# A change to a kernel

A Trainium2 kernel in Tile. Each change is traced through the code before it is run; then its result is given, and at the end why.

## The inputs

From the reference program:

~~~python
D_MODEL = 1024
BATCH = 1
SEQ = 256
DEPTH = 1
N_MIXERS = 3
GRID_W = 64
DEEPNORM_ALPHA = (2 * DEPTH) ** 0.25
DEEPNORM_BETA = (8 * DEPTH) ** -0.25
LN_EPS = 1e-5
GLA_HEADS = 4
GLA_KEY_DIM = D_MODEL // 2
GLA_VAL_DIM = D_MODEL
GLA_HEAD_K = GLA_KEY_DIM // GLA_HEADS
GLA_HEAD_V = GLA_VAL_DIM // GLA_HEADS
GLA_GATE_RANK = 16
GLA_TAU = 16.0
GLA_CHUNK = 64
GLA_NORM_EPS = 1e-6
GLA_IN_WIDTH = 2 * GLA_KEY_DIM + 2 * GLA_VAL_DIM + 2 * GLA_GATE_RANK
HYENA_ORDER = 2
HYENA_POS_EMB = 33
HYENA_FILTER_HIDDEN = 64
HYENA_DECAY_TARGET = 1e-2
HYENA_FAST_DECAY = 0.3
HYENA_SLOW_DECAY = 1.5
HYENA_WINDOW_SHIFT = 0.05
HYENA_FILTER_INIT = 0.05
NA_HEAD_DIM = 32
NA_HEADS = D_MODEL // NA_HEAD_DIM
NA_WIN_ROWS = 8
NA_WIN_COLS = 16
NA_QUERY_COLS = 16
NA_BAND_COLS = NA_WIN_COLS + NA_QUERY_COLS
N_EXPERTS = 32
TOP_K = 4
MOE_D_FF = D_MODEL
SWIGLU_ALPHA = 1.702
SWIGLU_LIMIT = 7.0
N_GLA_LAYERS = len(range(0, DEPTH, N_MIXERS))
N_NA_LAYERS = len(range(2, DEPTH, N_MIXERS))
~~~

The reference program's inputs, by name, type and shape:

~~~text
x: float32 [1, 256, 1024]
ln1_g: float32 [1, 1024]
ln1_b: float32 [1, 1024]
ln2_g: float32 [1, 1024]
ln2_b: float32 [1, 1024]
gla_w_in: float32 [1, 1024, 3104]
gla_gate_w2: float32 [1, 2, 16, 512]
gla_gate_b: float32 [1, 2, 512]
gla_norm_g: float32 [1, 256]
gla_w_out: float32 [1, 1024, 1024]
hy_w_in: float32 [0, 1024, 3072]
hy_b_in: float32 [0, 3072]
hy_conv_w: float32 [0, 3, 3072]
hy_conv_b: float32 [0, 3072]
hy_ffn_w1: float32 [0, 33, 64]
hy_ffn_b1: float32 [0, 64]
hy_sin_freq: float32 [0, 2, 64]
hy_ffn_w2: float32 [0, 64, 64]
hy_ffn_b2: float32 [0, 64]
hy_ffn_w3: float32 [0, 64, 4096]
hy_filt_bias: float32 [0, 2, 1024]
hy_w_out: float32 [0, 1024, 1024]
hy_b_out: float32 [0, 1024]
na_w_in: float32 [0, 1024, 3072]
na_b_in: float32 [0, 3072]
na_rpb: float32 [0, 32, 15, 31]
na_w_out: float32 [0, 1024, 1024]
na_b_out: float32 [0, 1024]
moe_router_w: float32 [1, 1024, 32]
moe_router_b: float32 [1, 32]
moe_w_gu: float32 [1, 32, 1024, 2048]
moe_b_gu: float32 [1, 32, 2048]
moe_w_down: float32 [1, 32, 1024, 1024]
moe_b_down: float32 [1, 32, 1024]
~~~

## The kernel

This version passes the check below.

~~~python
import concourse.bass as bass
import concourse.tile as tile
from concourse import mybir
from concourse._compat import with_exitstack
F32 = mybir.dt.float32
BF = mybir.dt.bfloat16
F32R = mybir.dt.float32r
I32 = mybir.dt.int32
U32 = mybir.dt.uint32
U8 = mybir.dt.uint8
AF = mybir.ActivationFunctionType
OP = mybir.AluOpType
AX = mybir.AxisListType
L, D, P = 256, 1024, 128
H, DK, DV = 4, 128, 256
NE, TOPK, CAP = 32, 4, 64
WIN = 3104
ALPHA = 2.0 ** 0.25
NSLOT = 23
NCH = 12
@with_exitstack
def encoder_kernel(ctx, tc, x, ln1_g, ln1_b, ln2_g, ln2_b, w_in, gate_w2, gate_b, norm_g, w_out,
                   router_w, router_b, w_gu, b_gu, w_down, b_down, out):
    nc = tc.nc
    dve, act, pe, pool, sync = nc.vector, nc.scalar, nc.tensor, nc.gpsimd, nc.sync
    ring = ctx.enter_context(tc.tile_pool(name="ring", bufs=1))
    fixed = ctx.enter_context(tc.tile_pool(name="fixed", bufs=1))
    work = ctx.enter_context(tc.tile_pool(name="work", bufs=2))
    psum = ctx.enter_context(tc.tile_pool(name="psum", bufs=1, space=bass.MemoryType.PSUM))
    dpool = ctx.enter_context(tc.tile_pool(name="dpool", bufs=1, space=bass.MemoryType.DRAM))
    ctx.enter_context(tc.manual_schedule())
    def slot(i, name, shape=(P, 2048), dt=F32):
        return ring.tile(list(shape), dt, name=name, tag=f"s{i}")
    def keep(shape, name, dt=F32, tag=None):
        return fixed.tile(list(shape), dt, name=name, **({"tag": tag} if tag else {}))
    def bank(i, name, shape=(P, 512), dt=F32):
        return psum.tile(list(shape), dt, name=name, tag=f"b{i}")
    def dram(t, off, ap):
        return bass.AP(tensor=t.tensor, offset=t.offset + off, ap=ap)
    def mm(o, l, r, start, stop):
        pe.matmul(o, l, r, start=start, stop=stop, skip_group_check=True)
    def mm3(o, lh, ll, rh, rl, start, stop):
        mm(o, lh, rh, start, False)
        mm(o, lh, rl, False, False)
        mm(o, ll, rh, False, stop)
    def cleave(src, hi, lo, eng):
        act.activation(hi, src, AF.Copy)
        eng.tensor_sub(lo, src, hi.bitcast(F32))
    def cleave_w(src, sh, sl, name, eng):
        hi, lo = (slot(i, name + p, (P, 2, 1024), F32R) for i, p in ((sh, "h"), (sl, "l")))
        cleave(src, hi, lo, eng)
        return hi, lo
    def copy(i, o, a):
        if i:
            act.activation(o, a, AF.Copy)
        else:
            dve.tensor_copy(o, a)
    order = [3, 18, 20, 6, 11, 7, 9, 4, 19, 13, 14, 21, 22, 2, 15, 5, 17, 12, 8, 16, 10, 1, 0]
    chunks = {}
    nload = [0]
    def weight(s, name, e, c, last=False):
        if last and c >= 8:
            t = slot(s, name, (P, 4, 512))
            h, j = divmod(c - 8, 2)
            n = 1 + (c == 11)
            for i in range(n):
                m = 4 // n
                sync.dma_start(t[:, i * m:(i + 1) * m, :],
                               dram(w_down, e * D * D + (j * 4 + i * m) * P * D + h * 512,
                                    [[D, P], [P * D, m], [1, 512]]))
            return t
        if c < 8:
            t = slot(s, name, (P, 2 * D))
            src = dram(w_gu, 0, [[2 * D, P], [1, 2 * D]])
            o = c * P * 2 * D
            big = D * 2 * D
        else:
            t = slot(s, name, (P, 2, D))
            src = dram(w_down, 0, [[D, P], [P * D, 2], [1, D]])
            o = (c - 8) * 2 * P * D
            big = D * D
        src = bass.AP(tensor=src.tensor, offset=src.offset + o + e * big, ap=[list(a) for a in src.ap])
        sync.dma_start(t, src)
        return t
    def next_slot():
        order.append(order.pop(0))
        return order[-1]
    late = {}
    def load_next():
        i = nload[0]
        if i == NCH * (NE - 5) and "ln2" not in late:
            if "rows" in late:
                late["ln2"] = slot(order.pop(0), "ln2", (P, 2, D))
                return
            late["rows"] = rows = slot(order.pop(0), "rows", (2, D))
            act.dma_start(rows[0:1], dram(ln2_g, 0, [[D, 1], [1, D]]))
            act.dma_start(rows[1:2], dram(ln2_b, 0, [[D, 1], [1, D]]))
        elif i < NCH * NE:
            chunks[i] = weight(next_slot(), f"w{i}", i // NCH, i % NCH, i // NCH == NE - 1)
            nload[0] += 1
    xs = slot(0, "xs", (P, 2, D))
    for t in range(2):
        for c in range(2):
            sync.dma_start(xs[:, t, c * 512:(c + 1) * 512], dram(x, t * P * D + c * 512, [[D, P], [1, 512]]))
    mis = slot(1, "mis")
    wgl = mis[:, 0:256].rearrange("p (k c) -> p k c", k=8)
    rw = mis[:, 256:512].rearrange("p (k c) -> p k c", k=8)
    ngb = mis[:, 768:1024]
    glow = mis[:33, 1024:1280]
    rbb = mis[:, 1536:1568]
    sum10 = mis[:, 1632:1696]
    lnT = keep((P, 16), "lnT")
    lnr = mis[:16, 1712:1840]
    sync.dma_start(wgl, dram(w_in, 3072, [[WIN, P], [P * WIN, 8], [1, 32]]))
    wgf = keep((P, 256), "wgf")
    wg = wgf.rearrange("p (k c) -> p k c", k=8)
    gT = wgf[:NE, :]
    c10 = keep((P, 2 * NE), "c10")
    sg = keep((P, 3, D), "sg", tag="xp")
    w2p = sg[:33, 2, :].rearrange("p (d c) -> p d c", d=2)
    pool.memset(w2p, 0.0)
    pool.memset(glow[32:33], 1.0)
    for d in range(2):
        act.dma_start(w2p[d * 16:(d + 1) * 16, d, :], dram(gate_w2, d * 16 * 512, [[512, 16], [1, 512]]))
    act.dma_start(w2p[32:33], dram(gate_b, 0, [[1024, 1], [512, 2], [1, 512]]))
    def load_in(ss, col, name):
        ts = []
        for c in range(4):
            t = slot(ss[c], f"{name}{c}", (P, 2, 1024))
            sync.dma_start(t, dram(w_in, 2 * c * P * WIN + col, [[WIN, P], [P * WIN, 2], [1, 1024]]))
            ts.append(t)
        return ts
    wqk = load_in((2, 3, 4, 5), 0, "wqk")
    sync.dma_start(ngb, dram(norm_g, 0, [[0, P], [1, DV]]))
    sync.dma_start(rw, dram(router_w, 0, [[NE, P], [P * NE, 8], [1, NE]]))
    sync.dma_start(rbb, dram(router_b, 0, [[0, P], [1, NE]]))
    sync.dma_start(lnr[0:8], dram(ln1_g, 0, [[P, 8], [1, P]]))
    sync.dma_start(lnr[8:16], dram(ln1_b, 0, [[P, 8], [1, P]]))
    wv = load_in((6, 7, 8, 9), 1024, "wv")
    ints = slot(19, "ints", (P, 10, P), I32)
    ji, jp, xor = (ints[:, i, :] for i in range(3))
    pool.iota(ji, pattern=[[1, P]], base=0, channel_multiplier=0)
    pool.iota(jp, pattern=[[0, P]], base=0, channel_multiplier=1)
    ident = keep((P, P), "ident")
    dve.tensor_tensor(ident, ji, jp, op=OP.is_equal)
    dve.tensor_tensor(xor, ji, jp, op=OP.bitwise_xor)
    alphai = work.tile([P, P], F32, name="alphai", tag="w")
    dve.tensor_scalar(alphai, ident, ALPHA, None, op0=OP.mult)
    tri = keep((P, P), "tri", BF)
    dve.tensor_tensor(tri, jp, ji, op=OP.is_lt)
    masks = keep((P, 7, P), "masks", U8, tag="wT")
    for i in range(7):
        mk = ints[:, 3 + i, :]
        dve.tensor_scalar(mk, xor, 1 << i, None, op0=OP.bitwise_and)
        pool.tensor_copy(masks[:, i, :], mk)
    ones = keep((P, P), "ones", BF)
    pool.memset(ones, 1.0)
    onesf = keep((P, P), "onesf")
    pool.memset(onesf, 1.0)
    iota32 = keep((P, NE), "iota32", U32)
    pool.iota(iota32, pattern=[[1, NE]], base=0, channel_multiplier=0)
    slots2 = keep((P, 2, CAP), "slots2")
    pool.iota(slots2, pattern=[[0, 2], [1, CAP]], base=1, channel_multiplier=0,
              allow_small_or_imprecise_dtypes=True)
    sel = keep((96, NE), "sel", BF)
    for r in range(3):
        dve.tensor_copy(sel[r * 32:(r + 1) * 32, :], ident[r * 32:(r + 1) * 32, r * 32:(r + 1) * 32])
    eps = keep((P, 2), "eps")
    pool.memset(eps[:, 0:1], 1e-6)
    pool.memset(eps[:, 1:2], 1e-5)
    dummy = keep((P, 1), "dummy")
    def preload(f):
        act.activation(dummy, eps[:, 0:1], f)
    wgs = slot(21, "wgs", (P, 2, 8, 32), F32R)
    wgs = (wgs[:, 0], wgs[:, 1])
    xT = (slot(10, "xTh", (P, 8, L), F32R), slot(22, "xTl", (P, 8, L), F32R))
    n = 0
    for t in range(2):
        for kk in range(2):
            pb = bank(n % 4, "pxT")
            for k in range(4):
                pe.transpose(pb[:, k * P:(k + 1) * P], xs[:, t, (kk * 4 + k) * P:(kk * 4 + k + 1) * P], ident)
            hi, lo = (v[:, kk * 4:kk * 4 + 4, t * P:(t + 1) * P] for v in xT)
            cleave(pb.rearrange("p (k t) -> p k t", k=4), hi, lo, dve)
            n += 1
            if n == 1:
                cleave(wgl, wgs[0], wgs[1], pool)
    pg = bank(4, "pglow")
    for k in range(8):
        mm3(pg[:32, :L], wgs[0][:, k, :], wgs[1][:, k, :], xT[0][:, k, :], xT[1][:, k, :], k == 0, k == 7)
    dve.tensor_copy(glow[:32], pg[:32, :L])
    wqk[0] = cleave_w(wqk[0], 16, 19, "wqk0", pool)
    A = slot(11, "A", (P, 2, H, L))
    na = slot(12, "na", (P, 4, 512))
    av = A.rearrange("p d (a h) t -> p (d a) (h t)", a=2)
    def gate_logits():
        for i in range(4):
            d, hh = divmod(i, 2)
            pb = bank(i, "plog")
            for h in range(2):
                hd = hh * 2 + h
                mm(pb[:, h * L:(h + 1) * L], w2p[:, d, hd * DK:(hd + 1) * DK], glow, True, True)
            dve.tensor_scalar(av[:, i, :], pb, 0.0, None, op0=OP.min)
            dve.scalar_tensor_tensor(na[:, i, :], av[:, i, :], 2.0, pb, op0=OP.mult, op1=OP.subtract)
        wqk[1] = cleave_w(wqk[1], 17, 2, "wqk1", dve)
        for i in range(4):
            act.activation(na[:, i, :], na[:, i, :], AF.Exp)
            if i == 1:
                wqk[2] = cleave_w(wqk[2], 18, 3, "wqk2", pool)
        wqk[3] = cleave_w(wqk[3], 20, 4, "wqk3", dve)
        for i in range(4):
            act.activation(na[:, i, :], na[:, i, :], AF.Ln, bias=1.0)
            dve.tensor_sub(av[:, i, :], av[:, i, :], na[:, i, :])
        for i in range(4):
            act.activation(av[:, i, :], av[:, i, :], AF.Exp, scale=1.0 / 16.0)
    QT = slot(13, "QT", (P, 2, H, L))
    KT = slot(14, "KT", (P, 2, H, L))
    KQ = slot(15, "KQ", (P, 2, H, L))
    scale = DK ** -0.5
    gate_logits()
    pqk = [bank(4 + h, "pqk") for h in range(H)]
    for c in range(4):
        hi, lo = wqk[c]
        for h in range(H):
            for j in range(2):
                cs = slice(j * 512 + h * DK, j * 512 + (h + 1) * DK)
                for kk in range(2):
                    k = 2 * c + kk
                    mm3(pqk[h][:, j * L:(j + 1) * L], hi[:, kk, cs], lo[:, kk, cs], xT[0][:, k, :], xT[1][:, k, :],
                        j == 0 and k == 0, k == 7)
        if c == 1:
            pt = bank(0, "plnT")
            pe.transpose(pt[:, :16], lnr, ident[:16, :16])
            dve.tensor_copy(lnT, pt[:, :16])
            dve.tensor_mul(wg, rw, lnT[:, 0:8][:, :, None].to_broadcast([P, 8, NE]))
            dve.tensor_reduce(sum10[:, :NE], wg.rearrange("p k e -> p e k"), axis=AX.X, op=OP.add)
            dve.tensor_mul(rw, rw, lnT[:, 8:16][:, :, None].to_broadcast([P, 8, NE]))
            dve.tensor_reduce(sum10[:, NE:], rw.rearrange("p k e -> p e k"), axis=AX.X, op=OP.add)
        if c == 2:
            pt = bank(1, "pc10")
            mm(pt[:, :64], onesf, sum10, True, True)
            dve.tensor_copy(c10, pt[:, :64])
            dve.tensor_add(c10[:, NE:], c10[:, NE:], rbb)
    steps = []
    def step(eng):
        i = len(steps)
        t = slot((16, 5, 17)[i % 3], f"step{i}", (P, 2, 1024), F32R)
        cleave((wv + wog)[i // 2][:, i % 2, :], t[:, 0], t[:, 1], eng)
        steps.append(t)
    wog = []
    step(dve)
    step(dve)
    for h in range(H):
        pb = pqk[h]
        act.activation(KQ[:, 1, h, :], pb[:, :L], AF.Copy, scale=scale)
        act.activation(KQ[:, 0, h, :], pb[:, L:], AF.Copy)
        dve.tensor_copy(KT[:, 0, h, :], pb[:, L:])
        pool.tensor_copy(KT[:, 1, h, :], KQ[:, 0, h, :])
        for j, d in ((0, 1), (1, 0)):
            dve.tensor_mul(QT[:, j, h, :], KQ[:, 1, h, :], A[:, d, h, :])
    step(dve)
    wog = load_in((19, 21, 2, 12), 2048, "wog")
    bg = slot(4, "bg", (96, 2 * D))
    bp = keep((96, 2 * D), "bp", BF)
    for r in range(3):
        sync.dma_start(bg[r * 32:(r + 1) * 32, :], dram(b_gu, 0, [[2 * D, NE], [1, 2 * D]]))
    for _ in range(4):
        load_next()
    bias_rows = [slice(64, 96), slice(32, 64), slice(64, 96)]
    def bias_sub(i):
        q = bias_rows[i]
        pool.tensor_sub(bg[q], bg[q], bp[q])
    def bias_copy(i):
        q = bias_rows[i]
        act.activation(bp[q], bg[q], AF.Copy)
    vob = (0, 1, 6, 7)
    pvo = {}
    def proj(i):
        k = i % 8
        hi, lo = steps[i][:, 0], steps[i][:, 1]
        for b in range(4):
            t, nn = divmod(b, 2)
            cs = slice(nn * 512, (nn + 1) * 512)
            ts = slice(t * P, (t + 1) * P)
            if k == 0:
                pvo[b] = bank(vob[b], "pvo")
            pb = pvo[b]
            mm3(pb, xT[0][:, k, ts], xT[1][:, k, ts], hi[:, cs], lo[:, cs], k == 0, k == 7)
            if i == 7:
                act.activation(vv[0][:, t, cs], pb, AF.Copy)
            elif i == 15:
                sgs = sg[:, t, cs]
                act.activation(sgs, pb, AF.Sigmoid)
                dve.tensor_mul(sgs, sgs, pb)
                pool.tensor_mul(sgs.rearrange("p (h v) -> p h v", h=2),
                                sgs.rearrange("p (h v) -> p h v", h=2),
                                ngb[:, None, :].to_broadcast([P, 2, DV]))
    AT = [keep((P, H, 2, P), f"AT{i}", tag=f"sw{i}") for i in range(2)]
    TT = [A, sg[:, 2, :].rearrange("p (d h m) -> p d h m", d=2, h=H)]
    tts = keep((P, D), "tts", tag="ya")
    off = 0
    for lev in range(2, 8):
        w = 2 * H * (L >> lev)
        TT.append(tts[:, off:off + w].rearrange("p (d h m) -> p d h m", d=2, h=H))
        off += w
    def qview(h, half, b):
        base = QT[:, 0, h, half * P:(half + 1) * P]
        ap = [list(base.ap[0]), [2 * b, P // (2 * b)], [H * L + b, 2]]
        if b > 1:
            ap.append([1, b])
        return bass.AP(tensor=base.tensor, offset=base.offset, ap=ap)
    scb = {}
    def score_level(lev):
        for hh in range(2):
            pb = bank(2 + (2 * (lev + 1) + hh) % 4, "psc")
            scb[lev, hh] = pb
            for h in range(2):
                hd = hh * 2 + h
                for half in range(2):
                    o = pb[:, (h * 2 + half) * P:(h * 2 + half + 1) * P]
                    kk = KQ[:, 0, hd, half * P:(half + 1) * P]
                    mm(o, kk, KQ[:, 1, hd, half * P:(half + 1) * P] if lev < 0 else qview(hd, half, 1 << lev),
                       True, True)
    def score_store(lev):
        for hh in range(2):
            dst = AT[0][:, hh * 2:hh * 2 + 2].rearrange("p h a t -> p (h a) t")
            src = scb[lev, hh].rearrange("p (a t) -> p a t", a=4)
            if lev < 0:
                dve.tensor_copy(dst, src)
            else:
                dve.copy_predicated(dst, masks[:, lev:lev + 1, :].to_broadcast([P, 4, P]), src)
    def advance(lev):
        b = 1 << lev
        tv = TT[lev].rearrange("p d h (m s) -> p d (h m) s", s=2)
        g = H * L // (2 * b)
        def decay(T, j, s, d):
            v = T[:, j].rearrange("p h (m s r) -> p (h m) s r", s=2, r=b)[:, :, s, :]
            dve.tensor_mul(v, v, tv[:, d, :, 1 - s:2 - s].to_broadcast([P, g, b]))
        for j in range(2):
            decay(KT, j, j, j)
        if lev < 6:
            for j in range(2):
                kv, kc = (T.rearrange("p h (m s r) -> p (h m) s r", s=2, r=2 * b)[:, :, j, :]
                          for T in (KT[:, j], KQ[:, 0]))
                act.activation(kc, kv, AF.Copy)
        decay(QT, 1, 1, 0)
        decay(QT, 0, 0, 1)
        t2 = TT[lev + 1].rearrange("p d h m -> p d (h m)")
        dve.tensor_mul(t2, tv[:, :, :, 0], tv[:, :, :, 1])
        score_store(lev)
    wo = []
    def load_wo(s):
        c = len(wo)
        t = slot(s, f"wo{c}", (P, 4, 512))
        sync.dma_start(t, dram(w_out, (c % 2) * 4 * P * D + (c // 2) * 512, [[D, P], [P * D, 4], [1, 512]]))
        wo.append(t)
    wos = []
    def step_wo(s, eng):
        i = len(wos)
        t = slot(s, f"wos{i}", (P, 2, 2, 512), F32R)
        cleave(wo[i // 2][:, i % 2 * 2:i % 2 * 2 + 2, :], t[:, 0], t[:, 1], eng)
        wos.append(t)
    vv = []
    score_level(-1)
    score_store(-1)
    for lev in range(7):
        score_level(lev)
        advance(lev)
        if lev == 0:
            load_next()
        proj(2 * lev)
        step(dve)
        if lev == 1:
            bias_copy(0)
            bias_sub(2)
        proj(2 * lev + 1)
        if lev < 6:
            step(dve)
        if lev == 0:
            act.activation(bp, bg, AF.Copy)
            bias_sub(0)
            bias_sub(1)
        elif lev < 3:
            bias_copy(lev)
        if lev == 1:
            vv.append(slot(8, "vv", (P, 2, D)))
        elif lev == 4:
            load_wo(21)
        elif lev == 5:
            load_wo(2)
        elif lev < 6:
            load_next()
            if lev == 2:
                load_next()
    step_wo(5, pool)
    load_wo(15)
    for jt in range(2):
        pb = bank(2 + jt, "poff")
        for h in range(H):
            js, is_ = slice(jt * P, (jt + 1) * P), slice((1 - jt) * P, (2 - jt) * P)
            mm(pb[:, h * P:(h + 1) * P], KT[:, jt, h, js], QT[:, 1 - jt, h, is_], True, True)
        copy(jt, AT[1][:, :, jt, :], pb.rearrange("p (h t) -> p h t", h=H))
    load_next()
    load_next()
    preload(AF.Sigmoid)
    proj(14)
    load_wo(12)
    step_wo(17, pool)
    proj(15)
    preload(AF.Sqrt)
    ss = work.tile([P, 2, H], F32, name="ss", bufs=1)
    rstd = work.tile([P, 2, H], F32, name="rstd", bufs=1)
    o2 = sg
    junk = keep((P, DV), "junk", tag="ya")
    o2T = [slot(i, f"o2T{i}", (P, 2, 4, L), F32R) for i in (8, 1)]
    po = {}
    def values(t, hh):
        pb = bank(4 - t * 2 + hh, "po")
        hs = slice(hh * 2, hh * 2 + 2)
        for h in range(2):
            hd = hh * 2 + h
            for jt in range(2):
                lhs = AT[0][:, hd, t, :] if jt == t else AT[1][:, hd, jt, :]
                mm(pb[:, h * DV:(h + 1) * DV], lhs, vv[0][:, jt, hd * DV:(hd + 1) * DV], jt == 0, jt == 1)
        for h in range(2):
            hd = hh * 2 + h
            act.activation(junk, pb[:, h * DV:(h + 1) * DV], AF.Square, accum_out=ss[:, t, hd:hd + 1])
        act.activation(rstd[:, t, hs], ss[:, t, hs], AF.Sqrt, scale=1.0 / DV, bias=eps[:, 0:1])
        dve.reciprocal(rstd[:, t, hs], rstd[:, t, hs])
        for h in range(2):
            hd = hh * 2 + h
            cs = slice(hd * DV, (hd + 1) * DV)
            dve.scalar_tensor_tensor(o2[:, t, cs], pb[:, h * DV:(h + 1) * DV], rstd[:, t, hd:hd + 1], sg[:, t, cs],
                                     op0=OP.mult, op1=OP.mult)
    def turn_o(t, kk):
        pb = bank(6 + kk, "poT")
        for k in range(4):
            kb = kk * 4 + k
            pe.transpose(pb[:, k * P:(k + 1) * P], o2[:, t, kb * P:(kb + 1) * P], ident)
        hi, lo = (o2T[kk][:, i, :, t * P:(t + 1) * P] for i in range(2))
        cleave(pb.rearrange("p (k t) -> p k t", k=4), hi, lo, dve)
    values(0, 0)
    step_wo(16, dve)
    values(0, 1)
    values(1, 0)
    turn_o(0, 0)
    turn_o(0, 1)
    step_wo(10, dve)
    values(1, 1)
    zT = keep((P, 8, P), "zT", tag="sw0")
    ln1 = (keep((P, D), "ln1g", tag="sw1"), keep((P, D), "ln1b", tag="ya"))
    act.dma_start(ln1[0], dram(ln1_g, 0, [[0, P], [1, D]]))
    act.dma_start(ln1[1], dram(ln1_b, 0, [[0, P], [1, D]]))
    ph = {}
    def out_proj(t, nn, k0=0, k1=8):
        if k0 == 0:
            ph[t, nn] = bank(((0, 1), (2, 3))[t][nn], "ph")
        for k in range(k0, k1):
            w = wos[nn * 4 + k // 2][:, :, k % 2, :]
            o = o2T[k // 4][:, :, k % 4, t * P:(t + 1) * P]
            mm3(ph[t, nn], o[:, 0], o[:, 1], w[:, 0], w[:, 1], k == 0, k == 7)
    xp = keep((P, 2, 3, D), "xp", BF, tag="xp")
    lnst = work.tile([P, 2, 2, 6], F32, name="lnst", bufs=1)
    mv = work.tile([P, 2, 2], F32, name="mv", bufs=1)
    rs = work.tile([P, 2], F32, name="rs", bufs=1)
    sd = work.tile([P, 2], F32, name="sd", bufs=1)
    posp = keep((P, 2, NE), "posp")
    gate = keep((P, 2, NE), "gate")
    mask = keep((P, 2, NE), "mask", BF)
    eqs = keep((P, 2, TOPK, NE), "eqs", tag="wT")
    dfs = work.tile([P, 2, TOPK], F32, name="dfs", bufs=1)
    exs = work.tile([P, 2, TOPK], F32, name="exs", bufs=1)
    sm = work.tile([P, 2], F32, name="sm", bufs=1)
    lg = work.tile([P, 2, NE], F32, name="lg", bufs=1)
    pl = []
    def residual(t, nn, n=1):
        w = 512 // n
        for i in range(n):
            cs = slice(nn * 512 + i * w, nn * 512 + (i + 1) * w)
            dve.scalar_tensor_tensor(xs[:, t, cs], xs[:, t, cs], ALPHA, ph[t, nn][:, i * w:(i + 1) * w],
                                     op0=OP.mult, op1=OP.add)
        dve.bn_stats(lnst[:, t, nn, :], xs[:, t, nn * 512:(nn + 1) * 512])
    def turn_z(t, nn, n=1):
        pb = bank(6 + nn, "pzT")
        for i in range(n):
            ks = range(i * 4 // n, (i + 1) * 4 // n)
            for k in ks:
                kb = nn * 4 + k
                pe.transpose(pb[:, k * P:(k + 1) * P], xs[:, t, kb * P:(kb + 1) * P], ident)
            act.activation(zT[:, nn * 4 + ks[0]:nn * 4 + ks[-1] + 1, :],
                           pb[:, ks[0] * P:(ks[-1] + 1) * P].rearrange("p (k t) -> p k t", k=len(ks)), AF.Copy)
    def stats(t):
        dve.bn_aggr(mv[:, t, :], lnst[:, t])
        act.activation(sd[:, t:t + 1], mv[:, t, 1:2], AF.Sqrt, bias=eps[:, 1:2])
        dve.tensor_scalar(lg[:, t, :], c10[:, :NE], mv[:, t, 0:1], None, op0=OP.mult)
    def inverse(t):
        dve.reciprocal(rs[:, t:t + 1], sd[:, t:t + 1])
        dve.scalar_tensor_tensor(lg[:, t, :], c10[:, NE:], sd[:, t:t + 1], lg[:, t, :], op0=OP.mult, op1=OP.subtract)
    def router(t, k0, k1):
        if not pl:
            pl.append(bank(0, "plg"))
        if t and len(pl) == 1:
            pl.append(bank(2, "plg"))
        for k in range(k0, k1):
            mm(pl[t][:, :NE], zT[:, k, :], wg[:, k, :], k == 0, k == 7)
    def normed(t, nn, nb=None):
        cs = slice(nn * 512, (nn + 1) * 512)
        if nb is None:
            dve.tensor_scalar(xs[:, t, cs], xs[:, t, cs], mv[:, t, 0:1], rs[:, t:t + 1], op0=OP.subtract, op1=OP.mult)
        else:
            act.activation(xs[:, t, cs], xs[:, t, cs], AF.Identity, scale=rs[:, t:t + 1], bias=nb)
    def first_part(t, nn):
        cs = slice(nn * 512, (nn + 1) * 512)
        act.activation(xp[:, t, 0, cs], xs[:, t, cs], AF.Copy)
    rests = [keep((P, D), "rest", tag="bdn"), zT.rearrange("p k t -> p (k t)")]
    def part(t, nn, i, eng=pool):
        cs = slice(nn * 512, (nn + 1) * 512)
        rest = rests[t][:, cs]
        if i == 0:
            eng.tensor_sub(rest, xs[:, t, cs], xp[:, t, 0, cs])
        elif i == 1:
            act.activation(xp[:, t, 1, cs], rest, AF.Copy)
        else:
            eng.tensor_sub(xp[:, t, 2, cs], rest, xp[:, t, 1, cs])
    mx = work.tile([P, 2, 8], F32, name="mx", bufs=1)
    mi = work.tile([P, 2, 8], U32, name="mi", bufs=1)
    oh0 = work.tile([P, 2, CAP], BF, name="oh")
    pp = []
    def top(t):
        dve.tensor_add(lg[:, t, :], lg[:, t, :], pl[t][:, :NE])
        dve.max(mx[:, t, :], lg[:, t, :])
        dve.max_index(mi[:, t, :], mx[:, t, :], lg[:, t, :])
        dve.tensor_tensor(eqs[:, t], iota32[:, None, :].to_broadcast([P, TOPK, NE]),
                          mi[:, t, :TOPK, None].to_broadcast([P, TOPK, NE]), op=OP.is_equal)
        with nc.allow_low_precision(reason="0 or 1"):
            dve.tensor_reduce(mask[:, t, :], eqs[:, t].rearrange("p k e -> p e k"), axis=AX.X, op=OP.add)
        if t == 0:
            pp.append(bank(1, "ppos"))
            mm(pp[0][:, :NE], tri, mask[:, 0, :], True, True)
            mm(pp[0][:, NE:2 * NE], ones, mask[:, 0, :], False, False)
        else:
            mm(pp[0][:, NE:2 * NE], tri, mask[:, 1, :], False, True)
    def places():
        dve.scalar_tensor_tensor(posp.rearrange("p t e -> p (t e)"), pp[0][:, :2 * NE], 1.0,
                                 mask.rearrange("p t e -> p (t e)"), op0=OP.add, op1=OP.mult)
        dve.tensor_tensor(oh0, slots2, posp[:, :, 0:1].to_broadcast([P, 2, CAP]), op=OP.is_equal)
    px0 = []
    def gather0(i):
        if not px0:
            px0.extend(bank(6 + kk, "pxg") for kk in range(2))
        for kk in range(2):
            for t in range(2):
                for k in range(4):
                    mm(px0[kk][:, k * CAP:(k + 1) * CAP], xp[:, t, i, (kk * 4 + k) * P:(kk * 4 + k + 1) * P],
                       oh0[:, t, :], t == 0 and i == 0 and k == 0, t == 1 and i == 2)
    def gates():
        dve.tensor_sub(dfs, mx[:, :, :TOPK], mx[:, :, 0:1].to_broadcast([P, 2, TOPK]))
        for t in range(2):
            act.activation(exs[:, t], dfs[:, t], AF.Exp, scale=rs[:, t:t + 1], accum_out=sm[:, t:t + 1])
        dve.reciprocal(sm, sm)
        dve.tensor_mul(exs, exs, sm[:, :, None].to_broadcast([P, 2, TOPK]))
        for t in range(2):
            dve.tensor_mul(eqs[:, t], eqs[:, t], exs[:, t, :, None].to_broadcast([P, TOPK, NE]))
        dve.tensor_reduce(gate, eqs.rearrange("p t k e -> p t e k"), axis=AX.X, op=OP.add)
    def bias_mm(pgl, e):
        for c in range(4):
            mm(pgl[c // 2][(c % 2) * 64:(c % 2) * 64 + 64, :], sel[:, e:e + 1].to_broadcast([96, CAP]),
               bp[:, c * 512:(c + 1) * 512], True, False)
    acc = {}
    def start_acc(t, nn):
        acc[t * 2 + nn] = bank(t * 2 + nn, "acc")
        mm(acc[t * 2 + nn], alphai, rests[0][:, nn * 512:(nn + 1) * 512], True, False)
    def affine(t, nn):
        cs = slice(nn * 512, (nn + 1) * 512)
        r = rests[0][:, cs]
        dve.tensor_add(r, xp[:, t, 0, cs], xp[:, t, 1, cs])
        dve.tensor_add(r, r, xp[:, t, 2, cs])
        dve.tensor_mul(r, r, ln1[0][:, cs])
        dve.tensor_add(r, r, ln1[1][:, cs])
    out_proj(0, 0, 0, 4)
    turn_o(1, 0)
    turn_o(1, 1)
    out_proj(0, 0, 4, 6)
    out_proj(1, 0, 0, 2)
    step_wo(5, pool)
    out_proj(1, 0, 2, 4)
    step_wo(17, dve)
    out_proj(1, 0, 4, 6)
    step_wo(16, dve)
    out_proj(0, 0, 6, 8)
    residual(0, 0)
    out_proj(1, 0, 6, 8)
    residual(1, 0)
    step_wo(10, pool)
    out_proj(0, 1, 0, 2)
    turn_z(0, 0)
    out_proj(1, 1, 0, 2)
    router(0, 0, 4)
    out_proj(0, 1, 2, 4)
    turn_z(1, 0)
    out_proj(1, 1, 2, 4)
    router(1, 0, 4)
    out_proj(0, 1, 4, 8)
    residual(0, 1)
    stats(0)
    out_proj(1, 1, 4, 6)
    turn_z(0, 1)
    inverse(0)
    normed(0, 0)
    first_part(0, 0)
    part(0, 0, 0)
    normed(0, 1)
    first_part(0, 1)
    part(0, 1, 0)
    out_proj(1, 1, 6, 8)
    residual(1, 1, 2)
    router(0, 4, 8)
    turn_z(1, 1, 2)
    stats(1)
    pgu0 = [bank(4 + i, f"pgu{i}") for i in range(2)]
    bias_mm(pgu0, 0)
    router(1, 4, 8)
    part(0, 0, 1)
    part(0, 0, 2)
    part(0, 1, 1)
    top(0)
    inverse(1)
    nb1 = work.tile([P, 1], F32, name="nb1", bufs=1)
    dve.scalar_tensor_tensor(nb1, mv[:, 1, 0:1], -1.0, rs[:, 1:2], op0=OP.mult, op1=OP.mult)
    normed(1, 0)
    normed(1, 1, nb1)
    first_part(1, 0)
    first_part(1, 1)
    part(1, 0, 0)
    top(1)
    places()
    part(1, 1, 0, dve)
    part(0, 1, 2)
    part(1, 0, 1)
    part(1, 1, 1)
    part(1, 0, 2, dve)
    part(1, 1, 2, dve)
    for i in range(3):
        gather0(i)
    sx = keep((P, 2, 512), "sx", tag="sw0")
    xgf = sx[:, 0, :]
    xg = xgf.rearrange("p (k s) -> p k s", k=8)
    tmp = {}
    def open_tiles():
        tmp["g"] = keep((P, 2, 512), "gl", tag="sw1")
        tmp["ya"] = keep((P, 2, 512), "ya", tag="ya")
        tmp["bdn"] = keep((NE, D), "bdn", tag="bdn")
        act.dma_start(tmp["bdn"], dram(b_down, 0, [[D, NE], [1, D]]))
    wT = keep((P, L), "wT", tag="wT")
    turn = [0]
    def misc(name):
        turn[0] ^= 1
        return bank(6 + turn[0], name)
    def scaled(pbs, xg):
        for h in range(2):
            o, i = xg[:, h * 4:h * 4 + 4, :], pbs[h].rearrange("p (k s) -> p k s", k=4)
            g, b = (lnT[:, j * 8 + h * 4:j * 8 + h * 4 + 4][:, :, None].to_broadcast([P, 4, CAP]) for j in range(2))
            dve.tensor_mul(o, i, g)
            dve.tensor_add(o, o, b)
    def gather(pcol, xg):
        oh = work.tile([P, 2, CAP], BF, name="oh")
        for t in range(2):
            dve.tensor_scalar(oh[:, t, :], slots2[:, 0, :], pcol(t), None, op0=OP.is_equal)
        pb = misc("pxg")
        for k in range(8):
            for i in range(6):
                mm(pb[:, k * CAP:(k + 1) * CAP], xp[:, i // 3, i % 3, k * P:(k + 1) * P], oh[:, i // 3, :],
                   i == 0, i == 5)
        return lambda: scaled((pb[:, :4 * CAP], pb[:, 4 * CAP:]), xg)
    def combine_w(pcol, gcol):
        pb = misc("pW")
        for t in range(2):
            w = work.tile([P, 2, CAP], F32, name="w", tag="w")
            dve.tensor_scalar(w, slots2, pcol(t), gcol(t), op0=OP.is_equal, op1=OP.mult)
            pe.transpose(pb[:, t * P:(t + 1) * P], w.rearrange("p a s -> p (a s)"), ident)
        return lambda: act.activation(wT, pb[:, :L], AF.Copy)
    def first_product(chunk, xg, pgl, bias, after=None, between=None):
        if not pgl:
            pgl = [bank(4 + i, f"pgu{i}") for i in range(2)]
            bias(pgl)
        for k in range(8):
            w = chunk(k)
            for c in range(4):
                mm(pgl[c // 2][(c % 2) * 64:(c % 2) * 64 + 64, :], xg[:, k, :], w[:, c * 512:(c + 1) * 512],
                   False, k == 7)
            if after:
                after()
            if between:
                between(k)
        return pgl
    def swiglu(pgl, fill, post=()):
        g, l, s, aT = tmp["g"][:, 0, :], tmp["g"][:, 1, :], sx[:, 1, :], tmp["ya"][:, 1, :]
        dve.tensor_scalar(g, pgl[0], 7.0, None, op0=OP.min)
        act.activation(s, g, AF.Sigmoid, scale=1.702)
        dve.tensor_scalar(l, pgl[1], 7.0, -7.0, op0=OP.min, op1=OP.max)
        dve.scalar_tensor_tensor(l, l, 1.0, g, op0=OP.add, op1=OP.mult)
        for f in fill:
            f()
        pb = misc("paT")
        for c in range(4):
            if c % 2 == 0:
                cs = slice(c * P, (c + 2) * P)
                dve.tensor_mul(s[:, cs], l[:, cs], s[:, cs])
            pe.transpose(pb[:, c * P:(c + 1) * P], s[:, c * P:(c + 1) * P], ident)
        act.activation(aT, pb, AF.Copy)
        for f in post:
            f()
    def second_product(chunk, after=None):
        y, aT = tmp["ya"][:, 0, :], tmp["ya"][:, 1, :]
        py = misc("py")
        for c in range(4):
            w = chunk(8 + c)
            for j in range(2):
                kk = 2 * c + j
                a0 = (kk % 4) * P + (kk // 4) * CAP
                for h in range(2):
                    mm(py[h * 64:(h + 1) * 64, :], aT[:, a0:a0 + CAP], w[:, j, h * 512:(h + 1) * 512],
                       kk == 0, kk == 7)
            if after:
                after()
        act.activation(y, py, AF.Copy)
    def last_expert(pgl, chunk, after):
        g, l, s, aT = tmp["g"][:, 0, :], tmp["g"][:, 1, :], sx[:, 1, :], tmp["ya"][:, 1, :]
        ys = (tmp["ya"][:, 0, :], xgf)
        pb = misc("paT")
        py = {}
        def turn(i):
            h = slice(i * 256, (i + 1) * 256)
            dve.tensor_scalar(g[:, h], pgl[0][:, h], 7.0, None, op0=OP.min)
            act.activation(s[:, h], g[:, h], AF.Sigmoid, scale=1.702)
            dve.tensor_scalar(l[:, h], pgl[1][:, h], 7.0, -7.0, op0=OP.min, op1=OP.max)
            dve.scalar_tensor_tensor(l[:, h], l[:, h], 1.0, g[:, h], op0=OP.add, op1=OP.mult)
            dve.tensor_mul(s[:, h], l[:, h], s[:, h])
            for c in (2 * i, 2 * i + 1):
                pe.transpose(pb[:, c * P:(c + 1) * P], s[:, c * P:(c + 1) * P], ident)
            act.activation(aT[:, h], pb[:, h], AF.Copy)
        def quarter(h, c, i):
            w = chunk(8 + 2 * h + c)
            for j in (2 * i, 2 * i + 1):
                a0 = j * P + c * CAP
                mm(py[h][(j % 2) * 64:(j % 2) * 64 + 64, :], aT[:, a0:a0 + CAP], w[:, j, :],
                   c == 0 and i == 0, c == 1 and i == 1)
        def spill(h):
            for t in range(2):
                mm(acc[t * 2 + h], wT[:, t * P:(t + 1) * P], ys[h], False, True)
            after(h)
        turn(0)
        py[0] = misc("py")
        quarter(0, 0, 0)
        turn(1)
        preload(AF.Sqrt)
        quarter(0, 1, 0)
        quarter(0, 0, 1)
        quarter(0, 1, 1)
        act.activation(ys[0], py[0], AF.Copy)
        py[1] = misc("py")
        quarter(1, 0, 0)
        quarter(1, 0, 1)
        spill(0)
        quarter(1, 1, 0)
        quarter(1, 1, 1)
        act.activation(ys[1], py[1], AF.Copy)
        spill(1)
    def scatter(last=False):
        y = tmp["ya"][:, 0, :]
        for t in range(2):
            for h in range(2):
                mm(acc[t * 2 + h], wT[h * 64:(h + 1) * 64, t * P:(t + 1) * P], y[h * 64:(h + 1) * 64, :], False, last)
    def pcol(e):
        return lambda t: posp[:, t, e:e + 1]
    def gcol(e):
        return lambda t: gate[:, t, e:e + 1]
    while nload[0] < NSLOT:
        load_next()
    scaled([pb[:, :4 * CAP] for pb in px0], xg)
    cnt = keep((1, 8), "cnt", I32)
    def overflow():
        hold = order[:4]
        many = nc.values_load(cnt[0:1, 0:1], min_val=0, max_val=L)
        with tc.If(many > CAP):
            cols = dpool.tile([2, 2, P, NE], F32, name="cols")
            for j, src in ((0, posp), (1, gate)):
                for t in range(2):
                    sync.dma_start(cols[j, t], src[:, t, :])
            with tc.For_i(0, NE, 1) as e:
                pg = work.tile([P, 2, 2], F32, name="pg", bufs=1)
                row = slot(hold[2], "row", (1, 2 * D))
                with nc.allow_non_contiguous_dma(reason="a column"):
                    for j in range(2):
                        for t in range(2):
                            base = cols[j, t]
                            sync.dma_start(pg[:, j, t:t + 1],
                                           bass.AP(tensor=base.tensor, offset=base.offset + e, ap=[[NE, P], [1, 1]]))
                sync.dma_start(row, bass.AP(tensor=b_gu.tensor, offset=b_gu.offset + e * (2 * D),
                                            ap=[[2 * D, 1], [1, 2 * D]]))
                for r in range(1, L // CAP):
                    dve.tensor_scalar(pg[:, 0, :], pg[:, 0, :], float(CAP), None, op0=OP.subtract)
                    p_, g_ = (lambda t: pg[:, 0, t:t + 1]), (lambda t: pg[:, 1, t:t + 1])
                    xo = slot(hold[3], "xo", (P, 8, CAP))
                    gather(p_, xo)()
                    combine_w(p_, g_)()
                    def chunk(c):
                        return weight(hold[c % 2], f"o{r}_{c}", e, c)
                    def bias_row(pgl):
                        for c in range(4):
                            mm(pgl[c // 2][(c % 2) * 64:(c % 2) * 64 + 64, :], onesf[0:1, :CAP],
                               row[:, c * 512:(c + 1) * 512], True, False)
                    pgl = first_product(chunk, xo, None, bias_row)
                    swiglu(pgl, [])
                    second_product(chunk)
                    scatter()
    e_over = NE - 2
    pending = False
    for e in range(NE):
        fill, post = [], []
        end = e == NE - 1
        def early(k):
            if k == 4:
                combine_w(pcol(e), gcol(e))()
        def first(k):
            if 2 <= k < 6:
                start_acc(*divmod(k - 2, 2))
            if k < 4:
                affine(*divmod(k, 2))
            elif k == 4:
                gates()
                preload(AF.Sigmoid)
        pgl = first_product(lambda c: chunks[NCH * e + c], xg, None if e else pgu0, lambda pgl: bias_mm(pgl, e), load_next,
                            early if end else first if e == 0 else None)
        if end:
            break
        if pending:
            scatter()
        if e == 0:
            open_tiles()
        if e == 1:
            for t in range(2):
                pt = misc("pgT")
                pe.transpose(pt[:NE, :P], gate[:, t, :], ident)
                act.activation(gT[:, t * P:(t + 1) * P], pt[:NE, :P], AF.Copy)
            pc = misc("pcnt")
            for t in range(2):
                mm(pc[:1, :NE], ones[:, :1], mask[:, t, :], t == 0, t == 1)
            cmax = keep((1, 8), "cmax")
            dve.max(cmax, pc[:1, :NE])
            dve.tensor_copy(cnt, cmax)
        if e == 2:
            for t in range(2):
                for nn in range(2):
                    mm(acc[t * 2 + nn], gT[:, t * P:(t + 1) * P], tmp["bdn"][:, nn * 512:(nn + 1) * 512], False, False)
        fill.append(combine_w(pcol(e), gcol(e)))
        post.append(gather(pcol(e + 1), xg))
        swiglu(pgl, fill, post)
        second_product(lambda c: chunks[NCH * e + c], load_next)
        if e == e_over:
            scatter()
            overflow()
        pending = e != e_over
        if e == NE - 3:
            rows, ln2 = late["rows"], late["ln2"]
            for j in range(2):
                for c in range(2):
                    pb = misc("pln2")
                    mm(pb, ident[0:2, j:j + 1].to_broadcast([2, P]), rows[:, c * 512:(c + 1) * 512], True, True)
                    act.activation(ln2[:, j, c * 512:(c + 1) * 512], pb, AF.Copy)
    st2 = work.tile([P, 2, 2, 6], F32, name="st2", bufs=1)
    mv2 = work.tile([P, 2, 2], F32, name="mv2", bufs=1)
    rs2 = work.tile([P, 2], F32, name="rs2", bufs=1)
    nb2 = work.tile([P, 1], F32, name="nb2", bufs=1)
    z = slot(next_slot(), "z", (P, 2, D))
    halves = [slice(0, 512), slice(512, 1024)]
    def stats2(h):
        for t in range(2):
            dve.bn_stats(st2[:, t, h, :], acc[t * 2 + h])
            if h:
                dve.bn_aggr(mv2[:, t, :], st2[:, t])
                act.activation(rs2[:, t:t + 1], mv2[:, t, 1:2], AF.Sqrt, bias=eps[:, 1:2])
    def store(t, a, b):
        sync.dma_start(dram(out, t * P * D + a, [[D, P], [1, b - a]]), z[:, t, a:b])
    def spread(t, h):
        dve.scalar_tensor_tensor(z[:, t, halves[h]], acc[t * 2 + h], mv2[:, t, 0:1], ln2[:, 0, halves[h]],
                                 op0=OP.subtract, op1=OP.mult)
    def shift(t, h):
        dve.scalar_tensor_tensor(z[:, t, halves[h]], z[:, t, halves[h]], rs2[:, t:t + 1], ln2[:, 1, halves[h]],
                                 op0=OP.mult, op1=OP.add)
    last_expert(pgl, lambda c: chunks[NCH * (NE - 1) + c], stats2)
    dve.reciprocal(rs2, rs2)
    dve.scalar_tensor_tensor(nb2, mv2[:, 1, 0:1], -1.0, rs2[:, 1:2], op0=OP.mult, op1=OP.mult)
    zh = z[:, 1, halves[1]]
    act.activation(zh, acc[3], AF.Identity, scale=rs2[:, 1:2], bias=nb2)
    pool.tensor_mul(zh, zh, ln2[:, 0, halves[1]])
    pool.tensor_add(zh, zh, ln2[:, 1, halves[1]])
    for t, h in ((0, 0), (0, 1), (1, 0)):
        spread(t, h)
        shift(t, h)
        store(t, h * 512, h * 512 + 512)
    store(1, 512, D)
_INS = ['x', 'ln1_g', 'ln1_b', 'ln2_g', 'ln2_b', 'gla_w_in', 'gla_gate_w2', 'gla_gate_b', 'gla_norm_g',
        'gla_w_out', 'moe_router_w', 'moe_router_b', 'moe_w_gu', 'moe_b_gu', 'moe_w_down', 'moe_b_down']
_OUT = (1, L, D)
def kernel(**inputs):
    import numpy as _np
    import concourse.bacc as _bacc
    from concourse.bass_utils import run_bass_kernel_spmd as _run
    nc = _bacc.Bacc("TRN2", target_bir_lowering=False, num_devices=1, dynamic_dma_scratch_size=64)
    arrays, args = {}, []
    for name in _INS:
        a = _np.ascontiguousarray(inputs[name])
        arrays[f"in_{name}_dram"] = a
        args.append(nc.dram_tensor(f"in_{name}_dram", a.shape, mybir.dt.from_np(a.dtype), kind="ExternalInput").ap())
    args.append(nc.dram_tensor("out_0_dram", _OUT, F32, kind="ExternalOutput").ap())
    with tile.TileContext(nc) as tc:
        encoder_kernel(tc, *args)
    r = _run(nc, [arrays], core_ids=[0])
    return r.results[0]["out_0_dram"]
~~~

## The check

Each version is built for the chip and then run in the instruction-level simulator with its race detector on. The run must end, and the outputs must be finite and agree with the reference within bounds. A version can fail by a data race, a semaphore race, a deadlock, NaN or inf, wrong values, a read of memory that it has not written, or a refusal by the build. The simulator fills memory that was never written with NaN and refuses most reads of bytes that still belong to an earlier tile. Tile gives a tile its slot at its first write; tiles of one tag take their slots in the order in which the code first writes them, while other ready work may be reordered; a deadlock over slots is found when the kernel is built. The race detector takes semaphore waits and drains, with what follows from them, as order. Queue order serves between TensorE's matmuls and transposes, except in the row-tile case below; on another engine it does not order a compute instruction's write after an earlier compute instruction's read, whatever the distance. It also counts as data races, when nothing orders them, two engines on one PSUM bank and 32-partition quadrant, reads included; two matmuls from different row tiles of one tiling mode into one bank and quadrant; and two Pool instructions in which different Q7 cores both read or both write the same 16 partitions, the cores being counted from each operand's start partition. A wait on an engine's compute instruction covers its earlier compute instructions. Most reads of SBUF or PSUM bytes last written under another tensor's name are refused, padding included.

## Change 1, to the kernel above

~~~diff
--- before.py
+++ after.py
@@ -672,7 +672,7 @@
                 mm(pb[:, k * CAP:(k + 1) * CAP], xp[:, i // 3, i % 3, k * P:(k + 1) * P], oh[:, i // 3, :],
                    i == 0, i == 5)
         return lambda: scaled((pb[:, :4 * CAP], pb[:, 4 * CAP:]), xg)
-    def combine_w(pcol, gcol):
+    def combine_w(pcol, gcol, wT):
         pb = misc("pW")
         for t in range(2):
             w = work.tile([P, 2, CAP], F32, name="w", tag="w")
@@ -693,14 +693,12 @@
             if between:
                 between(k)
         return pgl
-    def swiglu(pgl, fill, post=()):
-        g, l, s, aT = tmp["g"][:, 0, :], tmp["g"][:, 1, :], sx[:, 1, :], tmp["ya"][:, 1, :]
+    def swiglu(pgl, aT, post=()):
+        g, l, s = tmp["g"][:, 0, :], tmp["g"][:, 1, :], sx[:, 1, :]
         dve.tensor_scalar(g, pgl[0], 7.0, None, op0=OP.min)
         act.activation(s, g, AF.Sigmoid, scale=1.702)
         dve.tensor_scalar(l, pgl[1], 7.0, -7.0, op0=OP.min, op1=OP.max)
         dve.scalar_tensor_tensor(l, l, 1.0, g, op0=OP.add, op1=OP.mult)
-        for f in fill:
-            f()
         pb = misc("paT")
         for c in range(4):
             if c % 2 == 0:
@@ -710,8 +708,7 @@
         act.activation(aT, pb, AF.Copy)
         for f in post:
             f()
-    def second_product(chunk, after=None):
-        y, aT = tmp["ya"][:, 0, :], tmp["ya"][:, 1, :]
+    def second_product(chunk, y, aT, after=None):
         py = misc("py")
         for c in range(4):
             w = chunk(8 + c)
@@ -766,11 +763,10 @@
         quarter(1, 1, 1)
         act.activation(ys[1], py[1], AF.Copy)
         spill(1)
-    def scatter(last=False):
-        y = tmp["ya"][:, 0, :]
-        for t in range(2):
+    def scatter(wT, y, ts=(0, 1)):
+        for t in ts:
             for h in range(2):
-                mm(acc[t * 2 + h], wT[h * 64:(h + 1) * 64, t * P:(t + 1) * P], y[h * 64:(h + 1) * 64, :], False, last)
+                mm(acc[t * 2 + h], wT[h * 64:(h + 1) * 64, t * P:(t + 1) * P], y[h * 64:(h + 1) * 64, :], False, False)
     def pcol(e):
         return lambda t: posp[:, t, e:e + 1]
     def gcol(e):
@@ -801,9 +797,11 @@
                 for r in range(1, L // CAP):
                     dve.tensor_scalar(pg[:, 0, :], pg[:, 0, :], float(CAP), None, op0=OP.subtract)
                     p_, g_ = (lambda t: pg[:, 0, t:t + 1]), (lambda t: pg[:, 1, t:t + 1])
-                    xo = slot(hold[3], "xo", (P, 8, CAP))
+                    own = slot(hold[3], "own")
+                    xo = own[:, 0:512].rearrange("p (k s) -> p k s", k=8)
+                    yo, ao, wo_ = own[:, 512:1024], own[:, 1024:1536], own[:, 1536:1792]
                     gather(p_, xo)()
-                    combine_w(p_, g_)()
+                    combine_w(p_, g_, wo_)()
                     def chunk(c):
                         return weight(hold[c % 2], f"o{r}_{c}", e, c)
                     def bias_row(pgl):
@@ -811,17 +809,18 @@
                             mm(pgl[c // 2][(c % 2) * 64:(c % 2) * 64 + 64, :], onesf[0:1, :CAP],
                                row[:, c * 512:(c + 1) * 512], True, False)
                     pgl = first_product(chunk, xo, None, bias_row)
-                    swiglu(pgl, [])
-                    second_product(chunk)
-                    scatter()
+                    swiglu(pgl, ao)
+                    second_product(chunk, yo, ao)
+                    scatter(wo_, yo)
     e_over = NE - 2
-    pending = False
     for e in range(NE):
-        fill, post = [], []
+        post = []
         end = e == NE - 1
         def early(k):
+            if k == 3:
+                scatter(wT, tmp["ya"][:, 0, :])
             if k == 4:
-                combine_w(pcol(e), gcol(e))()
+                combine_w(pcol(e), gcol(e), wT)()
         def first(k):
             if 2 <= k < 6:
                 start_acc(*divmod(k - 2, 2))
@@ -834,8 +833,6 @@
                             early if end else first if e == 0 else None)
         if end:
             break
-        if pending:
-            scatter()
         if e == 0:
             open_tiles()
         if e == 1:
@@ -853,14 +850,16 @@
             for t in range(2):
                 for nn in range(2):
                     mm(acc[t * 2 + nn], gT[:, t * P:(t + 1) * P], tmp["bdn"][:, nn * 512:(nn + 1) * 512], False, False)
-        fill.append(combine_w(pcol(e), gcol(e)))
-        post.append(gather(pcol(e + 1), xg))
-        swiglu(pgl, fill, post)
-        second_product(lambda c: chunks[NCH * e + c], load_next)
+        take_w = combine_w(pcol(e), gcol(e), wT)
+        take_x = gather(pcol(e + 1), xg)
+        if e:
+            scatter(wT, tmp["ya"][:, 0, :], (0,))
+            post.append(lambda: scatter(wT, tmp["ya"][:, 0, :], (1,)))
+        post.extend((take_w, take_x))
+        swiglu(pgl, tmp["ya"][:, 1, :], post)
+        second_product(lambda c: chunks[NCH * e + c], tmp["ya"][:, 0, :], tmp["ya"][:, 1, :], load_next)
         if e == e_over:
-            scatter()
             overflow()
-        pending = e != e_over
         if e == NE - 3:
             rows, ln2 = late["rows"], late["ln2"]
             for j in range(2):
~~~

### Trace

1. Hunks in the diff's order.
   - `combine_w` takes `wT` as a parameter. It touches bank tag b6 or b7 through `misc("pW")`, and work tag "w".
   - `swiglu` loses `fill` and takes `aT`. The loop `for f in fill: f()` that stood before `pb = misc("paT")` is gone.
   - `second_product` takes `y` and `aT`.
   - `scatter` takes `wT`, `y` and a tuple `ts`; `stop` is always False. It touches banks b0 to b3.
   - `overflow` puts xo, yo, ao and wo_ inside one ring slot tile `own`.
   - The expert loop drops `pending`. `early` scatters at k == 3.
   - `scatter()` after `first_product` goes.
   - The main body makes `take_w` and `take_x`, scatters t = 0 before `swiglu`, and runs t = 1, `take_w` and `take_x` in `post`.
   - The `scatter()` before `overflow()` goes.

2. Shapes in `overflow`. `own` is 2048 fp32 columns: xo is 0:512 (8 x 64), yo 512:1024, ao 1024:1536, wo_ 1536:1792, which is 256 = L columns. The pieces are disjoint and inside the tile. The gather closure writes xo, `act.activation(wT, pb[:, :L], AF.Copy)` writes wo_, the aT copy writes ao, and `act.activation(y, py, AF.Copy)` writes yo, each before its reader. The slot keeps its default shape, 8 KiB per partition. This closes.

3. Does expert 30's scatter survive the move past `overflow()`? At e = 30 `wT` and `tmp["ya"]` hold expert 30's weights and y. `overflow` now writes wo_, yo and ao instead, besides `tmp["g"]`, `sx[:, 1, :]` and `pg`. Expert 31's `xg` is `sx[:, 0, :]`, untouched. At e = 31, `early` at k = 3 scatters, and only at k = 4 does `combine_w(pcol(e), gcol(e), wT)()` rewrite `wT`. `last_expert` later writes aT and y. Values and order agree.

4. Is every expert scattered once? Expert e-1 is scattered in iteration e for e = 1 to 30 (t = 0, then t = 1), and expert 30 at e = 31. At e = 0 `if e:` skips it. The lambda captures no loop-dependent value, and runs in its own iteration. Stop stays False, and `spill` closes with stop True. The e == 2 bias matmuls now precede expert 1's scatter, and addition does not care about that. Row halves h = 0 and h = 1 go to different banks, since the bank is `acc[t * 2 + h]`. This closes.

5. Does `wT` get overwritten before the t = 1 scatter reads it? `post` is [scatter t = 1, take_w, take_x] for e of 1 or more, so the copy into `wT` is written after the reads, and Tile tracks the write after read across engines. `y` is `ya[:, 0, :]`, the aT copy goes to `ya[:, 1, :]`, and the new y comes only in `second_product`. The data is right.

6. The two `misc` banks. `misc` flips `turn[0]` and returns `bank(6 + turn[0], name)`; the psum pool has bufs=1, so tag b6 and tag b7 hold one tile each. At e = 0, `turn[0]` starts at 0, and `first_product` uses none:
   - `combine_w`: "pW", turn 1, tag b7. Two transposes write it. Its only reader is the returned lambda, `take_w`.
   - `gather`: "pxg", turn 0, tag b6. 48 matmuls write it; its reader is the lambda `take_x`.
   - `swiglu`: "paT", turn 1, tag b7.
   - `second_product`: "py", turn 0, tag b6.

   So paT follows pW on b7, and py follows pxg on b6.

7. Is pW read before paT takes b7? In the old code `fill` held the combine closure and ran before `pb = misc("paT")`, so pW's read was written ahead of paT's first write. Now `take_w` is in `post`, and `for f in post: f()` stands after `act.activation(aT, pb, AF.Copy)`. The written order is:
   - PE: `pe.transpose(pb[...], s[...], ident)` into paT, the first write on b7.
   - ACT: `act.activation(aT, pb, AF.Copy)`.
   - ACT: `act.activation(wT, pb[:, :L], AF.Copy)`, the last access to pW.

   A tile's release depends on all its accessors, so pW frees b7 only after the third line. The first line needs that release. The second needs the first. The third is behind the second on ACT.

8. Could the third line move ahead of the second? By data alone, at e = 0 it depends only on pW's transposes. At e of 1 or more it also needs the t = 1 scatter matmuls, which need only the old `wT` and y but stand behind the paT transposes on PE. An order exists in which nothing blocks, so the cycle rests on each engine keeping the written order. The kernel enters `tc.manual_schedule()`, whose name says that the written order is the order. Its body is not printed. The VectorE and ScalarE queues are strict FIFO by the Trainium skill's page on PSUM, so once ACT has the aT copy in front, `take_w` cannot overtake. With the written order kept, the cycle is complete: PE waits on ACT's third line, ACT waits on PE's transpose.

9. Does the same happen with py on b6? `take_x` reads pxg in `post`, and `second_product` first writes py afterwards. That order is sound. At e = 31 `early` calls its closure at once, so pW is read before `misc("paT")` in `last_expert`. In `overflow` the closures are called at once too. The fault is only the main path, in every iteration from 0 to 30, whatever the parity: between pW and paT there is exactly one `misc`, pxg. At e = 1 the two pgT and one pcnt tiles shift the parity, but pW and paT still share a tag.

10. Could it be a stale read rather than a wait? That would need the builder to give b7 to paT with pW still to be read. Tile places the slot at the first write and frees it after the last accessor, so the transpose is held instead of overwriting, and a slot deadlock is found at build.

11. Weighing. The arithmetic, scatter order, `wT` and y lifetimes and overflow tile all close. The fault is the one in steps 7 and 8: pW's reader was moved behind paT, which needs pW's bank. It is met at e = 0, before any other change matters. The remaining doubt is whether the builder may hoist `take_w`; `manual_schedule` speaks against it. The forecast is a deadlock over the slot of b7, found when the kernel is built.

Verdict before the run: it deadlocks (chance of passing: 5 in 100).

### Result

The version deadlocked.

~~~text
DeadlockException: Deadlock detected!
Tile paT_1529 (needed by I-1531, InstMatmult from kernel.py::707) is waiting for a slot of tag 'b7' of pool 'psum' (bufs=1); all of that tag's slots are held by pW_1466.
Tile w31_1547 (needed by I-1548, InstDMACopy from kernel.py::83) is waiting for a slot of tag 's19' of pool 'ring' (bufs=1); all of that tag's slots are held by w8_761.
If the tiles on a line above must be live at the same time, raise bufs= for their tag or give some of them another tag.
  line 916, in kernel: with tile.TileContext(nc) as tc:
~~~

## Trying a fix

Steps 6 to 8 found it: paT_1529 (I-1531, line 707) wants b7, held by pW_1466; w31 waits on w8, expert 0's chunk, behind the stalled second product. pW must be allocated and read after paT, once `take_x` frees its bank, keeping the split scatter.

~~~diff
--- before.py
+++ after.py
@@ -851,10 +851,9 @@
                 for nn in range(2):
                     mm(acc[t * 2 + nn], gT[:, t * P:(t + 1) * P], tmp["bdn"][:, nn * 512:(nn + 1) * 512], False, False)
-        take_w = combine_w(pcol(e), gcol(e), wT)
         take_x = gather(pcol(e + 1), xg)
         if e:
             scatter(wT, tmp["ya"][:, 0, :], (0,))
             post.append(lambda: scatter(wT, tmp["ya"][:, 0, :], (1,)))
-        post.extend((take_w, take_x))
+        post.extend((take_x, lambda: combine_w(pcol(e), gcol(e), wT)()))
         swiglu(pgl, tmp["ya"][:, 1, :], post)
         second_product(lambda c: chunks[NCH * e + c], tmp["ya"][:, 0, :], tmp["ya"][:, 1, :], load_next)
~~~

The misc order becomes pxg, paT, pW, py. `take_x` reads pxg before pW takes its bank, and paT is copied before py takes the other. `wT` is rewritten after the t = 1 scatter. The parity shift at e = 1 keeps the alternation, and no space is added. The remaining risk is a fault in the relocated scatters or the overflow tile that the deadlock hid; it looks small. Chance of passing: 88 in 100.

The patched version passed the check.

The pass confirms that the patch cures the cycle; the patched version was not run on a chip. It gives up writing pW's transposes ahead of `swiglu`; the split scatter stays. "pW must be allocated and read after paT" is too strong: by the code, `gather` could come before `combine_w`, with `take_x` called before `swiglu`, so that paT reuses pxg's bank. That alternative was not run.

## Why change 1 failed

The deciding rule, which the message bears out: a first write waits until a slot of its tag is released, and with bufs=1 that means the last use of the tile that holds it. That use may not itself have to wait for the waiting write, by data or by its place in an engine's queue. In the original, `for f in fill: f()` ran before `pb = misc("paT")` and so protected these lines.

The trace in hindsight. The forecast before the first run was right. Step 7 decided it, by listing the transpose, the aT copy and the `take_w` copy in order and seeing that pW's release comes last; step 6 had recounted the parity (b7, b6, b7, b6).

Step 8 rested on a guess, that `manual_schedule` keeps the written order so that `take_w` is not hoisted. The result settles it for this case: the builder reported the deadlock. It also bears out step 10, since the builder held the transpose and did not overwrite. The failing version's later iterations, in step 9, were not run, since no program was built. The patched version then passed with the moved scatters in place, and the check found no second fault in it. The printed result does not show whether the branch in `overflow` was taken.

To carry over. When a deferred closure is moved past the first write of another tile, find whether the two tiles share a tag with no free slot; with alternating banks, count the allocations between. Then check that the held tile's last reader is written before that first write, or can run without waiting for it, by data or in its engine's queue. If the reader is moved earlier instead, check that no later line still needs the old contents of its destination.
